# A change to a kernel

A Trainium2 kernel in raw Bass. Each change is traced through the code before it is run; then its result is given, and at the end why.

## The inputs

From the reference program:

~~~python
D_MODEL = 1024
BATCH = 1
SEQ = 512
DEPTH = 1
HEAD_DIM = 64
MIX_WIDTH = D_MODEL
ATTN_WIDTH = MIX_WIDTH // 2
ATTN_Q_HEADS = ATTN_WIDTH // HEAD_DIM
ATTN_KV_HEADS = 2
KV_WIDTH = ATTN_KV_HEADS * HEAD_DIM
WINDOW = 128
ATTN_BLOCK = 128
RWKV_WIDTH = MIX_WIDTH // 4
RWKV_HEADS = RWKV_WIDTH // HEAD_DIM
DECAY_LORA = 64
ICLR_LORA = 64
RWKV_LN_EPS = 64e-5
GLA_VAL_WIDTH = MIX_WIDTH // 4
GLA_HEADS = 4
GLA_VAL_DIM = GLA_VAL_WIDTH // GLA_HEADS
GLA_KEY_WIDTH = GLA_VAL_WIDTH // 2
GLA_KEY_DIM = GLA_KEY_WIDTH // GLA_HEADS
GLA_GATE_LORA = 16
GLA_GATE_NORMALIZER = 16.0
GLA_CHUNK = 64
IN_SPLITS = (ATTN_WIDTH, KV_WIDTH, KV_WIDTH, ATTN_WIDTH,
             3 * RWKV_WIDTH, RWKV_WIDTH,
             GLA_KEY_WIDTH, GLA_KEY_WIDTH, GLA_VAL_WIDTH, GLA_VAL_WIDTH)
IN_WIDTH = 2 * ATTN_WIDTH + 2 * KV_WIDTH + 4 * RWKV_WIDTH + 2 * GLA_KEY_WIDTH + 2 * GLA_VAL_WIDTH
NORM_EPS = 1e-6
DEPTH_2 = 2
N_META = 16
BLOCK_Q = 128
ROPE_THETA = 10000.0
RMS_EPS = 1e-6
def setup_inputs(seed=0):
    out = dict(first_inputs(seed))
    for name, value in second_inputs(seed + 1).items():
        if name != "x":
            out[name + "_2"] = value
    return out
def setup_inputs(seed=0):
    import zlib
    import numpy as np
    out = dict(_drawn_inputs(seed))
    spreads = {}
    factors = {'attn_sinks': 4.357,
     'rwkv_mu_w': 8.0,
     'rwkv_a0': 4.001,
     'rwkv_k_k': 5.165,
     'rwkv_k_a': 2.887,
     'rwkv_ln_w': 3.394,
     'rwkv_ln_b': 4.687,
     'gla_gk_b': 3.448,
     'gla_norm_w': 3.373,
     'da_lambda_q1_2': 8.0,
     'da_subln_2': 3.265,
     'dsa_norm_2': 4.327,
     'dsa_idx_k_norm_2': 5.623,
     'ffn_norm_2': 2.877,
     'ffn_conv_b_2': 2.923}
    for name, (base, spread) in spreads.items():
        noise = np.random.default_rng([zlib.crc32(name.encode()), seed]).standard_normal(out[name].shape)
        drawn = base * np.exp(spread * noise) if base else spread * noise
        out[name] = __import__('jax').numpy.asarray(drawn.astype(out[name].dtype))
    for name, factor in factors.items():
        out[name] = (out[name] * factor).astype(out[name].dtype)
    return out
~~~

## The kernel

This version passes the check below. Parts that the changes do not touch are left out, as marked.

~~~python
import math
from contextlib import ExitStack
import numpy as np
from concourse import mybir
P = 128
D = 1024
KT = D // P
T1 = 512
META = 16
T2 = T1 + META
HALF = T2 // 2
KEEP = META - 4
TK = T2 - KEEP
HALF_K = TK // 2
# ... lines 15 to 17 left out
W_RING = 4
SPLIT = 2
BIG = 1e30
# ... lines 21 to 36 left out
N_OUT = 8
# ... lines 38 to 45 left out
S_DA = S_OUT1 + N_OUT
# ... lines 47 to 54 left out
def build(nc, ins, out_t):
# ... lines 56 to 75 left out
        def link(self, ins):
            self.did(ins)
            self.settle()
    psum = ctx.enter_context(nc.psum_tensor("banks", [P, 8, 512], F32))
# ... lines 80 to 82 left out
    ones = sb("ones", [P, P])
# ... lines 84 to 86 left out
    rs = sb("rs", [P, T2])
# ... lines 88 to 90 left out
    stat2 = sb("stat2", [P, 8])
    nlam = stat2[:, 4:5]
    eps_col = stat2[:, 7:8]
# ... lines 94 to 102 left out
    hn_raw = first.enter_context(nc.sbuf_tensor("hn_raw", [P, KT * (T2 + 1)], F32))
    hn1 = hn_raw[:, 0:KT * T2].rearrange("p (k t) -> p k t", k=KT)
    h1 = hn_raw[:, 0:KT * (T1 + 1)].rearrange("p (k t) -> p k t", k=KT)
# ... lines 106 to 263 left out
    otok = arena2[:, rope_at:rope_at + 5 * D].rearrange("p (n m) -> p n m", n=5)
# ... lines 265 to 278 left out
    KEYS = slice(META, T2)
    LATER = slice(P, T2)
    NL = T2 - P
    k_own, k_rs, k_inv = (prob_more[:, j, KEYS] for j in range(3))
# ... lines 283 to 302 left out
        return prob_flat[:, j, :]
    def dsa_prob(v, c):
        return prob_flat[:, v % 4 * 2 + c, :] if v % 4 < 2 else prob_more[:, (v % 4 - 2) * 2 + c, :]
    w_loaded = [sem(f"w_loaded{r}") for r in range(RING)]
# ... lines 307 to 313 stand in the diff
                   r_prod r_masked r_tokps r_toksb
        r_n0 r_nready r_tps r_tsb r_xps x_upd r_wps r_wsb r_wtsb r_mps r_ups r_usb r_kps r_sps r_ssb r_dps r_dsb r_yps r_ysb
                r_done x1_done
            rope_in rope_read rope_done v_ch v_tr v_tok a_sc a_max a_exp a_prob a_tr a_pt a_pv a_o
            hd_sq hd_sum hd_var hd_std hd_tr o_last_tr o_last_hi o_last hd_done res_done u_evac conv_done silu_done a_ready
            w_hi_done w_split_d w_negated sq_used x_hi o_hi o_split prod_done a_hi_done final_done y_sum
                    i_sc i_relu i_acc sel_done sel_spread q_last""".split()
    scattered = [sem(f"scattered{i}") for i in range(2)]
    S = {n: sem(n) for n in names}
    block = ctx.enter_context(nc.Block())
    def bank(b, n=T1):
        return psum[:, b, 0:n]
    def pair(g, parts=P):
        return psum[0:parts, 2 * (g % 3):2 * (g % 3) + 2, 0:HALF]
    def halves(v):
        return v.rearrange("p (a b) -> p a b", a=2)
    def kept_pair(g):
        return psum[:, 2 * (g % 3):2 * (g % 3) + 2, 0:HALF_K]
# ... lines 332 to 335 left out
    def in_bank(item):
        return bank(item % 8 if item < ALONE else 4 + (item - ALONE) % 2)
# ... lines 338 to 380 left out
    EPS = 1e-6
# ... lines 382 to 393 left out
    IDX_AT = {7: (0, 4), 8: (4, 8), 9: (8, 10), 10: (10, 12), 11: (12, 14), 12: (14, 16)}
    def idx_step(g, k):
        if g not in IDX_AT:
            return None
        first, end = IDX_AT[g]
# ... lines 399 to 433 left out
    def w_turn(n):
        return (n - S_DA) % W_RING, 16 * ((n - S_DA) // W_RING + 1)
    def split_at(n):
        r = w_turn(n)[0]
        return w_hi[:, r, :], w_lo[:, r, :]
    END = (slice(META, META + T1 // 2), slice(META + T1 // 2, T2))
    def tokens(v):
        return slice((0, KEEP, META)[max(0, v - 4)], T2)
# ... lines 442 to 447 left out
    def tensor_block2(pe):
# ... lines 449 to 453 left out
        ALL = ((0, HALF), (HALF, T2))
# ... lines 455 to 463 left out
        def norm_sum(v, parts=ALL):
# ... lines 465 to 467 left out
            last.then_inc(S["norm_sum"], 1)
        def project(s0, groups, v, free, after=None, parts=ALL, between=None, parts_of=None, pair_of=lambda g: g):
            for g in groups:
                w = slot(s0 + g)
                free(g)
                for k in range(KT):
                    if g == 0:
                        pe.wait_ge(S["hn_ready"], hn_base(v) + k + 1)
                    last = both(pair_of(g), w, (hn_hi, hn_lo), k, k, k == 0, k == KT - 1, parts_of(g) if parts_of else parts)
                    if k == KT - 1:
                        last.then_inc(S["slot_used"], 1)
# ... lines 479 to 623 left out
        def da_output():
# ... lines 625 to 632 left out
            for k in range(KT):
                pe.wait_ge(S["o_split"], k + 1)
                for g in range(2):
                    last = both(g, w[g], (o_hi, o_lo), k, k, k == 0, k == KT - 1)
                    if k == KT - 1:
                        last.then_inc(S["slot_used"], 1)
                if k + 2 < KT:
                    output_transposes(k + 2)
        def residual(s0, base, first_free, parts=ALL, first=0):
            for g in range(first, KT):
# ... lines 643 to 651 left out
                last.then_inc(S["slot_used"], 1)
        def residual_read(g, base):
            pe.wait_ge(S["res_done"], base + (7, 8, 6)[g])
        def ffn(i, v, s_up, s_down, base, up_parts=ALL, down_parts=ALL):
# ... lines 656 to 662 left out
            for g in range(KT - i):
# ... lines 664 to 667 left out
                for part in range(3):
# ... lines 669 to 673 left out
                    last.then_inc(S["slot_used"], 1)
                    n += 1
        pe.wait_ge(S["once_act"], 1)
# ... lines 677 to 696 left out
        first_two = [[w.rearrange("p (k m) -> p k m", k=KT) for w in split_at(S_DA + g)] for g in range(2)]
        def weight_rests(k, last):
            for g in range(2):
# ... lines 700 to 703 left out
                if last:
                    ins_.then_inc(S["slot_used"], 1)
        for g in range(2):
            pe.wait_ge(hi_loaded[g], 16)
        for k in range(KT):
            pe.wait_ge(S["hn_ready"], hn_base(2) + k + 1)
# ... lines 710 to 718 left out
        norm_sum(2)
        project(S_DA, range(2, N_DA), 2, da_free, da_after, between=first_da_scores)
        da_scores(2)
        v_transpose(7, 0)
        pe.wait_ge(S["once_dve"], 3)
# ... lines 724 to 729 left out
        def dsa_free(g):
# ... lines 731 to 733 left out
            if g == 7:
                pe.wait_ge(S["once_dve"], 9)
            g -= 3
            if g < G_QI:
                pe.wait_ge(S["once_dve"], 4)
            elif g < G_Q:
                pe.wait_ge(S["rope_read"], 8 + (g - G_QI) // 2 + 1)
            elif g < G_V:
                pe.wait_ge(S["rope_read"], 10 + (g - G_Q) // 2 + 1)
            else:
# ... lines 744 to 750 stand in the diff
            for k in range(KT):
                r = slice(32 * (k % 4), 32 * (k % 4) + 32)
                last = mm(psum[r, 5, 0:NL], wi_w[:, k, :], h[:, k, LATER], start=k < 4, stop=k >= 4)
            last.then_inc(S["once_pe"], 1)
        def index_weights_turned():
            pe.wait_ge(S["once_dve"], 6)
# ... lines 757 to 759 left out
        def index_key_folded():
            pe.wait_ge(S["once_dve"], 7)
            mm(psum[:, 7, 0:T1], fold[:, :], k_own, start=True, stop=True).then_inc(S["once_pe"], 1)
        def index_scores(g, k):
# ... lines 764 to 775 left out
            else:
                for b in range(2):
                    pe.wait_ge(scattered[b], 128 * 5)
                pe.wait_ge(S["once_dve"], 9)
# ... lines 780 to 807 left out
        def last_sum(a):
            pe.wait_ge(S["sq_used"], (KT - 1) * 5 - 1)
            mm(psum[:, 6 + a, 0:T1 // 2], ones[:, :], square_sum(6)[:, END[a]], start=True, stop=False)
            pe.wait_ge(S["norm_sq"], KT * 7 + a)
            mm(psum[:, 6 + a, 0:T1 // 2], ones[:, :], square(6, KT - 1)[:, END[a]], start=False, stop=True).then_inc(S["norm_sum"], 1)
        pe.wait_ge(S["res_done"], 24 + KT - 3)
        w = []
        for a in range(2):
            o = psum[:, 2 * ((KT - 1) % 3) + a, 0:T1 // 2]
            for k in range(FT):
                if a == 0 and k % 8 == 0:
                    w.append(slot(N_SLOTS - 3 + k // 8))
                mm(o, w[k // 8][0][:, k % 8, :], a_hi[:, k, END[a]], start=k == 0, stop=False)
                mm(o, w[k // 8][0][:, k % 8, :], a_lo[:, k, END[a]], start=False, stop=False)
                last = mm(o, w[k // 8][1][:, k % 8, :], a_hi[:, k, END[a]], start=False, stop=k == FT - 1)
                if a == 1 and k == 3:
                    last_sum(0)
            last.then_inc(S["slot_used"], 1)
        last_sum(1)
    def pool_block2(pool):
        g = nc.gpsimd
        def high_load(n):
            if n >= N_SLOTS:
                return
            if n >= S_DA + W_RING:
                pool.wait_ge(S["slot_used"], n - W_RING + 1)
            g.dma_start(split_at(n)[0], ins["weights"][n]).then_inc(hi_loaded[w_turn(n)[0]], 16)
        def low_sum(n):
            if n >= N_SLOTS:
                return
            pool.wait_ge(S["w_negated"], n - S_DA + 1)
            g.dma_start(split_at(n)[1], ins["weights"][n], accum_op=ALU.add).then_inc(lo_summed[w_turn(n)[0]], 16)
        def square_added(k):
            pool.wait_ge(S["norm_sq"], 2 * KT + k + 1)
# ... lines 842 to 852 left out
        pool.wait_ge(S["hn_ready"], 3 * KT)
        for n in range(S_DA, S_DA + W_RING):
            high_load(n)
        for k in range(KT):
            if k % 2 == 0:
                if k == 0:
                    low_sum(S_DA)
                if k < 6:
# ... lines 861 to 871 stand in the diff
            high_load(n + W_RING)
            if n > S_DA:
                low_sum(n + W_RING - 1)
            if n - S_DSA in SUMS_AT:
                rope_sums(SUMS_AT.index(n - S_DSA) + 10)
    def weight_high(act, n):
        if n >= N_SLOTS:
            return
        if n < S_DA:
            act.wait_ge(S["slot_used"], n - SPLIT + 1 if n >= S_SPLIT + SPLIT else S_IN1)
            act.wait_ge(*ring_loaded(n))
            nc.scalar.activation(ring_hi(n), ring_slot(n), ACT.Copy).then_inc(S["w_hi_done"], 1)
            return
        r, count = w_turn(n)
        act.wait_ge(hi_loaded[r], count)
        if n < S_DA + W_RING:
            act.wait_ge(S["slot_used"], S_DA)
        nc.scalar.activation(split_at(n)[1], split_at(n)[0].bitcast(F32), ACT.Copy, scale=-1.0).then_inc(S["w_negated"], 1)
    def act_block2(act, st):
        A = nc.scalar.activation
# ... lines 892 to 894 left out
        def ahead(n):
            weight_high(act, n + W_RING - 1)
        def norm_tile(v, k, gain):
            t = tokens(v)
            if v < 6:
                A(hn_hi[:, k, t], h[:, k, t], ACT.Identity, scale=gain(k)).then_inc(S["x_hi"], 1)
            if k >= 3:
                act.wait_ge(S["sq_used"], (KT - 1) * (v - 2) + k - 2)
            A(square(v, k)[:, t], h[:, k, t], ACT.Square).then_inc(S["norm_sq"], 1)
# ... lines 904 to 912 stand in the diff
                    ahead(s0 + parts * g + part)
                act.wait_ge(S["res_done"], base + g + 1)
                norm_tile(v, g, gain)
# ... lines 916 to 932 left out
        def da_exps(v):
# ... lines 934 to 937 left out
            for c in range(2):
                if hd is None:
                    dst, src = halves(prob(v, c)), psum[:, 2 * c:2 * c + 2, 0:HALF]
                else:
                    dst, src = prob(v, c)[:, 0:keys(n)], psum[:, 2 * (v % 2) + c, 0:keys(n)]
                A(dst, src, ACT.Exp, bias=stat[:, v % 4, c:c + 1], scale=-1.0, accum_out=esum[:, 2 * v + c:2 * v + c + 1]).then_inc(S["a_exp"], 1)
        def da_attention():
# ... lines 945 to 963 left out
            def root(batch, a, b):
                act.wait_ge(S["hd_var"], batch + 1)
                A(oroot[:, a:b], oroot[:, a:b], ACT.Sqrt).then_inc(S["hd_std"], 1)
            def high(j):
                output_high(j, 0, ACT.Identity, scale=stat2[:, 5:6])
# ... lines 969 to 976 left out
            last_high(0, ACT.Identity, scale=stat2[:, 5:6])
# ... lines 978 to 983 left out
        def dsa_exps(v):
            p, n = DSA_UNITS[v]
            for c in range(1 if p is None else 2):
                act.wait_ge(S["a_max"], DA_N + 2 * v + c + 1)
                x = dsa_prob(v, c)[:, 0:T2 if p is None else keys(n)]
                last = A(x, x, ACT.Exp, bias=stat[:, v % 4, c:c + 1], scale=-1.0, accum_out=stat[:, v % 4, 2 + c:3 + c])
            last.then_inc(S["a_exp"], 1)
        def dsa_attention():
# ... lines 992 to 1001 left out
            def high(first, end):
                for p in range(first, end):
# ... lines 1004 to 1013 left out
        def ffn(i, v, s_up):
            t = tokens(v + 1)
# ... lines 1016 to 1027 left out
            product_high(FT - 1)
        act.wait_ge(S["meta_in"], 16)
        for k in range(KT):
            act.wait_ge(S["x1_done"], k + 1)
# ... lines 1032 to 1037 stand in the diff
            return kz[:, m // 2, :]
        for i in range(8):
            if i:
                ahead(S_DA + 2 * i)
# ... lines 1042 to 1044 left out
            ahead(S_DA + 2 * i + 1)
        scatter(7, 3, to_k)
        for g in range(16, N_DA):
# ... lines 1048 to 1050 left out
            ahead(S_DA + g)
        da_attention()
        residual(3, S_DAO, 1, 0, lambda k: col("ffn_norm", k))
        act.dma_start(cosT, ins["cosT"]).then_inc(S["rope_in"], 16)
        act.dma_start(sinT, ins["sinT"]).then_inc(S["rope_in"], 16)
# ... lines 1056 to 1067 stand in the diff
                    dsa_exps(v)
            ahead(S_DSA + g)
            for u in range(*IDX_AT.get(g + 1, (0, 0))):
                act.wait_ge(S["i_sc"], u + 1)
                for c in range(2):
                    if u >= 2:
                        act.wait_ge(S["i_acc"], 2 * (u - 2) + c + 1)
                    A(idx_relu(u, c), idx_bank(u, c), ACT.Relu, scale=0.125).then_inc(S["i_relu"], 1)
# ... lines 1076 to 1078 left out
                    act.dma_start(sel[16 * j:16 * j + 16, 3, :], sel[0:16, 3, :]).then_inc(S["sel_spread"], 16)
            if g > G_V:
                to_tokens(g - G_V - 1)
        to_tokens(7)
# ... lines 1083 to 1101 stand in the diff
        nc.vector.tensor_tensor(ring_lo(n), ring_slot(n), ring_hi(n).bitcast(F32), ALU.subtract).then_inc(S["w_split_d"], 1)
    def vector_block2(ve, st):
        V = nc.vector
        def norm_tile(v, k, gain):
            t = tokens(v)
            if v < 6:
                ve.wait_ge(S["x_hi"], KT * v + k + 1)
                V.scalar_tensor_tensor(out=hn_lo[:, k, t], in0=h[:, k, t], scalar=gain(k), in1=hn_hi[:, k, t].bitcast(F32),
                                       op0=ALU.mult, op1=ALU.subtract).then_inc(S["hn_ready"], 1)
            if k and v > 2:
                ve.wait_ge(S["norm_sq"], KT * v + k + 1)
                if k > 1:
                    ve.wait_ge(S["sq_used"], (KT - 1) * (v - 2) + k - 1)
# ... lines 1115 to 1123 stand in the diff
        def tables_times(f):
            st.did(V.tensor_scalar(cosT, cosT, f, None, ALU.mult))
            st.link(V.tensor_scalar(sinT, sinT, f, None, ALU.mult))
        rs2 = halves(rs[:, :])
        cos2, sin2 = halves(cosT), halves(sinT)
        def rope(i, s0, g):
            ve.wait_ge(S["slot_used"], s0 + g + 2)
# ... lines 1131 to 1150 left out
        def da_values():
# ... lines 1152 to 1155 left out
            for j in range(8):
# ... lines 1157 to 1161 left out
                ve.wait_ge(S["slot_used"], S_DA + 16 + j + 1)
# ... lines 1163 to 1178 left out
        def da_last_queries():
# ... lines 1180 to 1184 left out
            last.then_inc(S["once_dve"], 1)
        def da_soft(v):
            hd, n = DA_UNITS[v]
            ve.wait_ge(S["a_sc"], v + 1)
            if hd is None:
                V.tensor_reduce(stat[:, v % 4, 0:2], psum[:, 0:4, 0:HALF].rearrange("p (c a) t -> p c a t", c=2), AX.XY, ALU.min).then_inc(S["a_max"], 1)
# ... lines 1191 to 1201 left out
        def da_attention():
# ... lines 1203 to 1225 left out
            def scale(hd):
# ... lines 1227 to 1264 left out
        def dsa_soft(v):
# ... lines 1266 to 1269 left out
            if p is None:
                V.tensor_tensor_reduce(out=halves(dsa_prob(v, 0)), in0=psum[:, 2 * (v % 2):2 * (v % 2) + 2, 0:HALF], in1=halves(sel[:, 3, :]),
                                       scale=-0.125, scalar=BIG, op0=ALU.add, op1=ALU.min, accum_out=stat[:, v % 4, 0:1]).then_inc(S["a_max"], 2)
            else:
                bias = sel[:, n - 1, 0:keys(n)] if n else causalf[:, :]
# ... lines 1275 to 1316 left out
        def residual(v, s0, parts, base, gain=None, groups=KT):
            for g in range(groups):
                ve.wait_ge(S["slot_used"], s0 + parts * (g + 1))
                x = h[:, g, tokens(v)]
# ... lines 1321 to 1327 left out
        def ffn(i, v, s_up, s_down, base, gain=None):
# ... lines 1329 to 1331 left out
            t = tokens(v + 1)
# ... lines 1333 to 1336 left out
            for g in range(N_UP):
                n = N_UP * i + g
                ve.wait_ge(S["slot_used"], s_up + g + 1)
                if i == 0:
                    V.tensor_tensor(halves(u_in[:, g % 4, 2:T2 + 2]), pair(g), rs2, ALU.mult).then_inc(S["u_evac"], 1)
                else:
                    V.tensor_tensor(halves(u_in[:, g % 4, KEEP + 2:T2 + 2]), kept_pair(g), halves(rs[:, KEEP:T2]), ALU.mult).then_inc(S["u_evac"], 1)
# ... lines 1344 to 1352 left out
                    ve.wait_ge(S["conv_done"], n + 1)
                    V.tensor_tensor(c, u_c[:, (g - 1) % 4, t], c, ALU.mult).then_inc(S["prod_done"], 1)
                elif g:
# ... lines 1356 to 1364 stand in the diff
                st.did(V.scalar_tensor_tensor(out=y1(g), in0=y1(g), scalar=small[:, 16 + g:17 + g], in1=rs[:, 0:T1], op0=ALU.mult, op1=ALU.mult))
            if 0 < g <= KT:
                ve.wait_ge(S["dve_step"], scaled + g)
# ... lines 1368 to 1370 left out
        ve.wait_ge(S["once_act"], 1)
        st.link(V.tensor_tensor(stat2[:, 4:5], stat2[:, 3:4], stat2[:, 2:3], ALU.subtract))
        st.did(V.tensor_scalar(stat2[:, 4:5], stat2[:, 4:5], -LAMBDA_INIT, None, ALU.add))
        st.link(V.tensor_scalar(stat2[:, 5:6], col("subln"), 1.0 - LAMBDA_INIT, None, ALU.mult))
        norm_scale(2)
        ve.wait_ge(S["rope_in"], 48)
        st.did(V.scalar_tensor_tensor(out=cosT, in0=cosT, scalar=-0.125, in1=rs[:, :], op0=ALU.mult, op1=ALU.mult))
        st.link(V.scalar_tensor_tensor(out=sinT, in0=sinT, scalar=-0.125, in1=rs[:, :], op0=ALU.mult, op1=ALU.mult))
        for i in range(8):
            if i == 4:
                tables_times(-8.0)
            rope(i, S_DA, 2 * i)
            if i == 0:
                V.tensor_tensor(wi_w, wi_w, col("dsa_norm", 0, 8).rearrange("p (k o) -> p k o", o=1).to_broadcast([P, KT, 32]), ALU.mult).then_inc(S["once_dve"], 1)
# ... lines 1385 to 1391 left out
        ve.wait_ge(S["rope_in"], 80)
        ve.wait_ge(S["slot_used"], S_DSA + 1)
        V.tensor_scalar(k_own, bank(0), col("idx_norm"), col("half_sign"), ALU.mult, ALU.mult).then_inc(S["once_dve"], 1)
# ... lines 1395 to 1404 stand in the diff
        V.tensor_tensor(wch[:, LATER], psum[:, 5, 0:NL], rs[:, LATER], ALU.mult).then_inc(S["once_dve"], 1)
        ve.wait_ge(S["once_dve"], 4)
        V.tensor_tensor(k_own, k_own, k_rs, ALU.mult).then_inc(S["once_dve"], 1)
# ... lines 1408 to 1410 left out
        V.tensor_copy(ki2[:, KEYS], bank(7)).then_inc(S["once_dve"], 1)
        for n, w in TILES[1:]:
            last = V.tensor_scalar(wtok[0:w, n - 1, :], psum[0:w, 3, 8 * (n - 1):8 * n], 8.0 ** -0.5, None, ALU.mult)
        last.then_inc(S["once_dve"], 1)
        ve.wait_ge(S["once_dve"], 9)
# ... lines 1416 to 1463 left out
        for j in range(8):
            ve.wait_ge(S["slot_used"], S_DSA + G_V + j + 1)
# ... lines 1466 to 1474 left out
        residual(5, S_DSAO, 1, 16, lambda k: col("ffn_norm", 8 + k))
        ffn(1, 5, S_UP1, S_DOWN1, 24)
        last = KT - 1
# ... lines 1478 to 1488 stand in the diff
                    V.tensor_tensor(h[:, k, END[a]], h[:, k, END[a]], rs[:, END[a]], ALU.mult).then_inc(S["final_done"], 1)
                else:
# ... lines 1491 to 1500 stand in the diff
        sp.dma_start(c_col, ins["c_col"]).then_inc(S["c_in"], 16)
        for k, half in ((0, "x_in"), (4, "x_in_2")):
            sp.dma_start(h[:, k:k + 4, META:T2], ins["xT"][:, k:k + 4, :]).then_inc(S[half], 16)
        for r in range(RING):
            if r == 4:
                sp.dma_start(cols[:, :], ins["columns"]).then_inc(S["params_in"], 16)
            sp.dma_start(ring[:, r, :], ins["weights"][r]).then_inc(w_loaded[r], 16)
        def refill(n):
            if n < S_IN1 + RING1:
                sp.wait_ge(S["slot_used"], n - RING + 1)
            elif n < S_SPLIT + RING1:
                sp.wait_ge(S["slot_used"], n - RING1 + 1)
            else:
                sp.wait_ge(*split_of(n - RING1))
            sp.dma_start(ring_slot(n), ins["weights"][n]).then_inc(ring_loaded(n)[0], 16)
        for n in range(RING, S_IN1):
            refill(n)
        sp.dma_start(lora1, ins["lora1"]).then_inc(S["lora_in"], 16)
        for n in range(S_IN1, S_IN1 + 6):
            refill(n)
        sp.dma_start(lora2, ins["lora2"]).then_inc(S["c_in"], 16)
        sp.dma_start(cond, ins["cond"]).then_inc(S["cond_in"], 16)
        sp.dma_start(ident[:, :], ins["ident"]).then_inc(S["tables_in"], 16)
        sp.dma_start(alibi, ins["alibi"]).then_inc(S["tables_in"], 16)
        for n in range(S_IN1 + 6, S_IN1 + 10):
            refill(n)
        sp.dma_start(h[:, :, 0:META], ins["metaT"]).then_inc(S["meta_in"], 16)
        for dst, name in ((bones, "bones"), (causalf[:, :], "causalf"), (rmask[:, :], "rmask"),
                          (lvlmask[:, :, :], "lvlmask"), (glamask[:, :, :], "glamask"), (diagmask[:, :], "diagmask"), (gblock[:, :], "gblock"),
                          (reset64[:, :], "reset64"), (reset128[:, :], "reset128")):
            sp.dma_start(dst, ins[name]).then_inc(S["consts_in"], 16)
        for n in range(S_IN1 + 10, S_DA):
            refill(n)
            j = n - S_IN1 - 19
            if 0 <= j < N_GATE:
                if j:
                    sp.wait_ge(S["gate_used"], j)
                sp.dma_start(gate_w, ins["gate_w"][j]).then_inc(S["gate_in"], 16)
        def dsa_scatter(i):
            sp.wait_ge(S["rope_done"], i + 1)
            for r in range(4):
                m = 4 * ((i - 8) % 2 if i < 10 else (i - 10) % 4) + r
                dst = (qi_sb if i < 10 else qs if i < 14 else kz)[:, m // 2, :]
                for half, src in enumerate((rope_t(i, 0), rope_t(i, 3))):
                    at = 64 * (m % 2) + 32 * half
                    t = LATER if i < 10 else slice(0, T2)
                    sp.dma_start(dst[at:at + 32, t], src[32 * r:32 * r + 32, t]).then_inc(scattered[i % 2], 16)
# ... lines 1548 to 1554 stand in the diff
                store(a, k, k + 4 - 2 * a)
        sp.wait_ge(S["out_stored"], 16 * 6)
    @block.tensor
    def _(pe):
# ... lines 1559 to 1569 left out
        def norm_sums1():
            for k in range(KT):
                pe.wait_ge(S["norm_sq"], k + 1)
                last = mm(bank(1), ones[:, :], hn1[:, k, 0:T1], start=k == 0, stop=k == KT - 1)
            last.then_inc(S["norm_sum"], 1)
        pe.wait_ge(S["zero_cols"], 1)
        norm_sums1()
        def ada_columns(q):
            pe.wait_ge(S["ada_copied"], q + 1)
            for j in range(4):
                last = mm(psum[:, (6, 7, 3, 2)[q], j:j + 1], ada_row[:, q, j * P:(j + 1) * P], ones[:, 0:1], start=True, stop=True)
            last.then_inc(S["ada_cols"], 1)
        pe.wait_ge(S["c_silu"], 1)
        for q in range(4):
# ... lines 1584 to 1589 left out
            last.then_inc(S["slot_used"], 4)
# ... lines 1591 to 1600 left out
        def in1(item, g, between=None):
            w = split_slot(S_IN1 + g)
            free_bank(item)
            for k in range(KT):
                if g == 1:
                    pe.wait_ge(S["hn_ready"], KT + k + 1)
                last = three(in_bank(item), w, k, h1_hi(k), h1_lo(k), k == 0, k == KT - 1)
                if k == KT - 1:
                    last.then_inc(S["slot_used"], 1)
# ... lines 1610 to 1612 left out
        for k in range(KT):
            pe.wait_ge(S["hn_ready"], k + 1)
            mm(bank(0), w[:, k, :], h1[:, k, 1:T1 + 1], start=k == 0, stop=False)
        pe.wait_ge(S["lora_in"], 16)
# ... lines 1617 to 1619 left out
        last.then_inc(S["slot_used"], 1)
        pe.wait_ge(S["shift_diff"], KT)
        pe.wait_ge(S["lora_scaled"], KT)
# ... lines 1623 to 1628 left out
        pe.wait_ge(S["c_in"], 32)
        for j in range(5):
            free_bank(8 + j)
            mm(bank((8 + j) % 8), lora2[:, j, :], (low if j < 4 else glow), start=True, stop=True).then_inc(S["lora_done"], 1)
# ... lines 1633 to 1789 left out
        for j in range(2):
            pe.wait_ge(S["g_ovar"], 2 + j + 1)
            spread_columns(bank(6 + j), g_cols[:, 8 * j:8 * j + 8]).then_inc(S["g_osum"], 1)
# ... lines 1793 to 1907 left out
        for g in range(N_OUT):
            w = split_slot(S_OUT1 + g)
            for j, k in enumerate(MIX_ORDER):
                if g == 0:
                    pe.wait_ge(S["hn_ready"], 2 * KT + j + 1)
                last = three(bank(OUT_BANKS[g]), w, k, mix_hi(k), mix_lo(k), j == 0, j == KT - 1)
            last.then_inc(S["slot_used"], 1)
            if g == N_OUT - 2:
                pe.wait_ge(S["once_dve"], 1)
                pe.wait_ge(S["norm_sq"], KT + 1)
                mm(psum[:, OUT_BANKS[0], 0:2], ones[:, :], stat2[:, 0:2], start=True, stop=True).then_inc(S["once_pe"], 1)
        pe.wait_ge(S["y_sum"], KT - 2)
        mm(bank(1), ones[:, :], hn1[:, 0, 0:T1], start=True, stop=False)
        pe.wait_ge(S["norm_sq"], 2 * KT)
        mm(bank(1), ones[:, :], hn1[:, KT - 1, 0:T1], start=False, stop=True).then_inc(S["norm_sum"], 1)
        tensor_block2(pe)
    @block.gpsimd
    def _(pool):
# ... lines 1926 to 1937 left out
        pool.wait_ge(S["slot_used"], S_IN1 + N_IN1)
# ... lines 1939 to 1957 left out
    def _(act):
        A = nc.scalar.activation
        st = Steps(act, S["act_step"])
        act.wait_ge(S["c_in"], 16)
        act.wait_ge(S["zero_cols"], 2)
        st.link(A(eps_col, ones[:, 0:1], ACT.Copy, scale=EPS))
        A(c_pad[:, :, 0:1], c_col.rearrange("p (k o) -> p k o", o=1), ACT.Silu).then_inc(S["c_silu"], 1)
        for k in range(KT):
            if k % 4 == 0:
# ... lines 1967 to 1973 stand in the diff
        for k in range(KT):
            act.wait_ge(S["hn_ready"], k + 1)
            A(h1_hi(k), h1[:, k, 1:T1 + 1], ACT.Copy).then_inc(S["x_hi"], 1)
        weight_high(act, S_SPLIT)
        weight_high(act, S_SPLIT + 1)
        def take(item):
            if item == 1:
                act.wait_ge(S["slot_used"], S_SPLIT)
            elif item < 8 and item != 0:
                act.wait_ge(S["slot_used"], S_IN1 + item)
# ... lines 1984 to 1987 left out
            else:
                act.wait_ge(S["slot_used"], S_IN1 + item - 6 + 1)
# ... lines 1990 to 1992 left out
        def ahead(g):
            act.wait_ge(S["slot_used"], S_IN1 + g + 1)
            weight_high(act, S_IN1 + g + SPLIT)
# ... lines 1996 to 2011 left out
        for j in range(2):
            take(8 + j)
            evac(sg[:, j, :], 8 + j, ACT.Sigmoid, bias=col("w0", j)).then_inc(done, 1)
        for j in range(2):
            take(10 + j)
            evac(asig[:, j, :], 10 + j, ACT.Sigmoid, bias=col("a0", j)).then_inc(done, 1)
        take(12)
        evac(gz, 12, ACT.Identity, bias=col("gk_b")).then_inc(done, 1)
        for j in range(4):
# ... lines 2021 to 2023 left out
            if j == 0:
                act.wait_ge(S["g_absz"], 1)
                st.link(A(norm_tmp[:, 0:T1], norm_tmp[:, 0:T1], ACT.Exp))
                A(norm_tmp[:, 0:T1], norm_tmp[:, 0:T1], ACT.Ln, bias=1.0).then_inc(S["g_ln"], 1)
        act.wait_ge(S["v1_trans"], 1)
        A(v1tok, psum[:, 7, 0:512].rearrange("p (a b) -> p a b", a=4), ACT.Copy).then_inc(S["v1_tok"], 1)
        def s1_exp(u):
# ... lines 2031 to 2037 left out
            A(small[:, o + 6:o + 8], small[:, o + 6:o + 8], ACT.Exp).then_inc(S["s1_exp"], 1)
# ... lines 2039 to 2047 left out
        def late(j):
# ... lines 2049 to 2051 left out
            evac(dst, ALONE + j, scale=f).then_inc(done, 1)
        def g_power(lv):
            act.wait_ge(S["g_diff"], lv + 1)
            A(g_e(lv), g_e(lv), ACT.Exp, scale=1.0 / 16).then_inc(S["g_exp"], 1)
        act.wait_ge(S["cond_in"], 16)
        A(cond, cond, ACT.Silu).then_inc(S["c_silu"], 1)
# ... lines 2058 to 2072 left out
        A(g_d[:, 1, :], g_d[:, 1, :], ACT.Exp, scale=1.0 / 16).then_inc(S["g_exp"], 1)
        A(g_d[:, 0, :], g_b, ACT.Exp, scale=1.0 / 16).then_inc(S["g_exp"], 1)
# ... lines 2075 to 2087 left out
        A(r_dec, sg, ACT.Copy, scale=-math.exp(-0.5)).then_inc(S["r_pointwise"], 1)
        act.wait_ge(S["r_inputs"], 1)
        A(r_e[:, E_DOWN], r_b, ACT.Exp, scale=-1.0)
        A(r_e[:, E_UP], r_b, ACT.Exp).then_inc(S["r_pointwise"], 1)
# ... lines 2092 to 2097 left out
        A(r_cols[:, 0:16], r_cols[:, 0:16], ACT.Sqrt).then_inc(S["r_pointwise"], 1)
        act.wait_ge(S["r_inputs"], 3)
        A(r_e[:, E_DEC], r_dec, ACT.Exp).then_inc(S["r_pointwise"], 1)
# ... lines 2101 to 2106 left out
        for j in range(2):
            act.wait_ge(S["g_ovar"], j + 1)
            A(g_cols[:, 8 * j:8 * j + 8], g_cols[:, 8 * j:8 * j + 8], ACT.Sqrt).then_inc(S["g_osq"], 1)
# ... lines 2110 to 2125 left out
        for i in range(2):
            act.wait_ge(S["r_wps"], 2 + 2 * i + 2)
            r_copy(r_wt, i, 1, scale=-1.0).then_inc(S["r_wsb"], 1)
# ... lines 2129 to 2143 left out
        for i in range(2):
            act.wait_ge(S["r_norm_dve"], i + 3)
            A(r_cols[:, 16 + 8 * i:24 + 8 * i], r_cols[:, 16 + 8 * i:24 + 8 * i], ACT.Sqrt).then_inc(S["r_norm_act"], 1)
# ... lines 2147 to 2152 left out
        for g in range(N_OUT):
            act.wait_ge(S["slot_used"], S_OUT1 + g + 1)
            if g + SPLIT < N_OUT:
                weight_high(act, S_OUT1 + g + SPLIT)
            if g < N_OUT - 1:
                A(y1(g), bank(OUT_BANKS[g]), ACT.Copy)
            A(hn1[:, g, 0:T1], bank(OUT_BANKS[g]), ACT.Square).then_inc(S["norm_sq"], 1)
# ... lines 2160 to 2172 stand in the diff
        V = nc.vector
# ... lines 2174 to 2183 stand in the diff
        ve.wait_ge(S["params_in"], 16)
        for q in range(4):
            k = 2 * q
            ve.wait_ge(S["ada_cols"], q + 1)
            st.link(V.tensor_tensor(ada[:, 4 * q:4 * q + 4], psum[:, (6, 7, 3, 2)[q], 0:4], col("ada_b", 4 * q, 4), ALU.add))
            st.link(V.scalar_tensor_tensor(out=small[:, 8 + k:10 + k], in0=ada[:, 4 * q + 2:4 * q + 4], scalar=1.0, in1=col("norm_pre", k, 2), op0=ALU.add, op1=ALU.mult))
            for j in range(2):
                V.tensor_scalar(h1[:, k + j, 1:T1 + 1], h1[:, k + j, 1:T1 + 1], small[:, 8 + k + j:9 + k + j], ada[:, 4 * q + j:4 * q + j + 1],
                                ALU.mult, ALU.add).then_inc(S["hn_ready"], 1)
            if q:
                ve.wait_ge(S["hn_ready"], k)
                for j in (k - 2, k - 1):
                    V.tensor_tensor(zb_d(j), h1[:, j, 0:T1], h1[:, j, 1:T1 + 1], ALU.subtract).then_inc(S["shift_diff"], 1)
        ve.wait_ge(S["hn_ready"], KT)
        for k in range(KT - 2, KT):
            V.tensor_tensor(zb_d(k), h1[:, k, 0:T1], h1[:, k, 1:T1 + 1], ALU.subtract).then_inc(S["shift_diff"], 1)
        ve.wait_ge(S["lora_in"], 16)
        for k in range(KT):
            V.tensor_scalar(loraW[:, k, 0:64], loraW[:, k, 0:64], col("mu_w", k), None, ALU.mult)
            V.tensor_scalar(loraW[:, k, 64:P], loraW[:, k, 64:P], col("mu_a", k), None, ALU.mult).then_inc(S["lora_scaled"], 1)
        weight_low(ve, S_SPLIT)
        ve.wait_ge(S["slot_used"], S_SPLIT)
        ve.wait_ge(S["shift_diff"], KT)
        for k in range(KT):
            ve.wait_ge(S["x_hi"], k + 1)
            V.tensor_tensor(h1_lo(k), h1[:, k, 1:T1 + 1], h1_hi(k).bitcast(F32), ALU.subtract).then_inc(S["hn_ready"], 1)
# ... lines 2210 to 2216 left out
        def gate_sum(j):
            ve.wait_ge(S["c_silu"], 2)
            ve.wait_ge(S["gate_in"], 16 * (j + 1))
            if j:
                ve.wait_ge(S["gate_used"], j)
            V.tensor_tensor_reduce(out=gate_w, in0=gate_w, in1=cond, scale=1.0, scalar=0.0,
                                   op0=ALU.mult, op1=ALU.add, accum_out=ada[:, N_ADA + j:N_ADA + j + 1]).then_inc(S["gate_used"], 1)
# ... lines 2224 to 2226 left out
        V.scalar_tensor_tensor(out=norm_tmp[:, 0:T1], in0=gz, scalar=-1.0, in1=gz, op0=ALU.mult, op1=ALU.min).then_inc(S["g_absz"], 1)
        weight_low(ve, S_IN1 + 7 + SPLIT)
        ve.wait_ge(S["g_ln"], 1)
        st.link(V.scalar_tensor_tensor(out=gz, in0=gz, scalar=0.0, in1=norm_tmp[:, 0:T1], op0=ALU.min, op1=ALU.subtract))
# ... lines 2231 to 2349 left out
        V.reciprocal(r_cols[:, 0:16], r_cols[:, 0:16]).then_inc(S["r_inputs"], 1)
# ... lines 2351 to 2436 left out
            V.tensor_tensor(mix_lo(k), mix[:, k, :], mix_hi(k).bitcast(F32), ALU.subtract).then_inc(S["hn_ready"], 1)
# ... lines 2438 to 2617 left out
~~~

## The check

Each version is built for the chip and then run in the instruction-level simulator with its race detector on. The run must end, and the outputs must be finite and agree with the reference within bounds. A version can fail by a data race, a semaphore race, a deadlock, NaN or inf, wrong values, a read of memory that it has not written, or a refusal by the build. The simulator fills memory that was never written with NaN and refuses most reads of bytes that still belong to an earlier tile.

## Change 1, to the kernel above

~~~diff
--- before.py
+++ after.py
@@ -307,7 +307,7 @@
     hi_loaded = [sem(f"hi_loaded{r}") for r in range(W_RING)]
     lo_summed = [sem(f"lo_summed{r}") for r in range(W_RING)]
     names = """once_dve once_pe once_act r_sums r_pointwise r_inputs r_norm_pe r_norm_dve r_norm_act slot_used params_in x_in consts_in meta_in out_stored dve_step act_step
-        c_in c_silu x_in_2 cond_in ada_copied ada_cols lora_in gate_in gate_used norm_sq norm_sum norm_var norm_std hn_ready shift_diff lora_scaled
+        c_in c_silu x_in_2 cond_in ada_copied ada_cols lora_in gate_in gate_used norm_sq norm_sum  norm_std hn_ready shift_diff lora_scaled
         lora_done in1_evac zeroed zero_cols
         s1_scores s1_soft s1_exp s1_prob s1_trans s1_pt s1_pv s1_out v1_trans v1_tok
         g_absz g_ln g_cum g_diff tables_in g_exp g_lvl g_score g_taken g_zero g_tr g_trc g_qk g_sc g_sd g_ops g_ost g_osq g_osum g_ovar g_done
@@ -744,7 +744,7 @@
                 pe.wait_ge(S["v_ch"], 8 + g + (g == N_DSA - 4) - G_V + 1)
         def index_key_sums():
             pe.wait_ge(S["once_act"], 2)
-            pe.wait_ge(S["norm_var"], 5)
+            pe.wait_ge(S["norm_std"], 5)
             mm(psum[:, 6, 0:T1], ones[:, :], prob1(0)[:, KEYS], start=True, stop=True).then_inc(S["once_pe"], 1)
         def index_weights():
             pe.wait_ge(S["once_dve"], 2)
@@ -861,11 +861,11 @@
                     low_sum(S_DA + 1 + k // 2)
             if k:
                 square_added(k)
-        pool.wait_ge(S["norm_var"], 3)
+        pool.wait_ge(S["norm_std"], 3)
         g.memset(da_qlast, 0.0).then_inc(S["zeroed"], 1)
         for n in range(S_DA, N_SLOTS):
             if n == S_DSA + 6:
-                pool.wait_ge(S["norm_var"], 5)
+                pool.wait_ge(S["norm_std"], 5)
                 g.memset(qlast, 0.0).then_inc(S["zeroed"], 1)
             if n == S_DSAO:
                 output_rests(8)
@@ -904,9 +904,8 @@
         def norm_root(v):
             act.wait_ge(S["norm_sum"], v + 1)
             r = halves(rs[:, tokens(v)])
-            A(r, psum[:, 6:8, 0:HALF if v < 5 else HALF_K], ACT.Sqrt, scale=1.0 / D, bias=eps_col).then_inc(S["norm_std"], 1)
-            if v == 2:
-                A(stat2[:, 6:7], ones[:, 0:1], ACT.Exp)
+            st.link(A(r, psum[:, 6:8, 0:HALF if v < 5 else HALF_K], ACT.Ln, scale=1.0 / D, bias=eps_col))
+            A(r, r, ACT.Exp, scale=-0.5).then_inc(S["norm_std"], 1)
         def residual(v, s0, parts, base, gain=None, groups=KT):
             for g in range(groups):
                 for part in range(parts):
@@ -1032,6 +1031,7 @@
             norm_tile(2, k, lambda k: col("da_norm", k))
             if k == 3:
                 weight_high(act, S_DA + W_RING - 1)
+        A(stat2[:, 6:7], ones[:, 0:1], ACT.Ln)
         def to_plain_q(m):
             return qs[:, m // 2, :]
         def to_k(m):
@@ -1056,12 +1056,14 @@
         ffn(0, 3, S_UP0)
         residual(4, S_DOWN0, 3, 8, lambda k: col("dsa_norm", k))
         ahead(S_DSA)
+        A(stat2[:, 6:7], ones[:, 0:1], ACT.Ln)
         act.wait_ge(S["slot_used"], S_DSA + 1)
         A(prob1(0)[:, KEYS], bank(0), ACT.Square).then_inc(S["once_act"], 1)
         norm_root(4)
         ahead(S_DSA + 1)
         act.wait_ge(S["once_dve"], 5)
-        A(k_inv, k_inv, ACT.Sqrt).then_inc(S["once_act"], 1)
+        st.link(A(k_inv, k_inv, ACT.Ln, bias=eps_col))
+        A(k_inv, k_inv, ACT.Exp, scale=-0.5).then_inc(S["once_act"], 1)
         for g in range(2, N_DSA):
             if g == N_DSA - 1:
                 for v in range(2):
@@ -1083,19 +1085,22 @@
         dsa_attention()
         residual(5, S_DSAO, 1, 16, lambda k: col("ffn_norm", 8 + k))
         ffn(1, 5, S_UP1)
-        A(stat2[:, 6:7], ones[:, 0:1], ACT.Sqrt)
+        A(stat2[:, 6:7], ones[:, 0:1], ACT.Ln)
         residual(6, S_DOWN1, 3, 24, groups=KT - 1)
         for k in range(KT - 1):
             A(h[:, k, META:T2], h[:, k, META:T2], ACT.Identity, scale=col("final_norm", k)).then_inc(S["x_hi"], 1)
         act.wait_ge(S["sq_used"], (KT - 1) * 4 + KT - 3)
         def last_root(a):
             act.wait_ge(S["norm_sum"], 7 + a)
-            A(rs[:, END[a]], psum[:, 6 + a, 0:T1 // 2], ACT.Sqrt, scale=1.0 / D, bias=eps_col).then_inc(S["norm_std"], 1)
+            r = rs[:, END[a]]
+            st.link(A(r, psum[:, 6 + a, 0:T1 // 2], ACT.Ln, scale=1.0 / D, bias=eps_col))
+            A(r, r, ACT.Exp, scale=-0.5).then_inc(S["norm_std"], 1)
         for a in range(2):
             act.wait_ge(S["res_done"], 24 + KT + a)
             A(square(6, KT - 1)[:, END[a]], h[:, KT - 1, END[a]], ACT.Square).then_inc(S["norm_sq"], 1)
             if a == 0:
                 last_root(0)
+                A(stat2[:, 6:7], ones[:, 0:1], ACT.Ln)
         last_root(1)
     def weight_low(ve, n):
         ve.wait_ge(S["w_hi_done"], n - S_SPLIT + 1)
@@ -1115,9 +1120,6 @@
                 V.tensor_tensor(square_sum(v)[:, t], square_sum(v)[:, t], square(v, k)[:, t], ALU.add).then_inc(S["sq_used"], 1)
         def norm_scale(v):
             ve.wait_ge(S["norm_std"], v + 1)
-            r = rs[:, tokens(v)]
-            V.reciprocal(r, r).then_inc(S["norm_var"], 1)
-            ve.wait_ge(S["norm_var"], v + 1)
         def scale_tables():
             st.did(V.tensor_tensor(cosT, cosT, rs[:, :], ALU.mult))
             st.link(V.tensor_tensor(sinT, sinT, rs[:, :], ALU.mult))
@@ -1356,9 +1358,11 @@
                     product_rest(g // 2 - 1)
             product_rest(FT - 1)
             residual(v + 1, s_down, 3, base, gain, KT - i)
+        ve.wait_ge(S["slot_used"], S_DA)
+        for n in range(S_DA, S_DA + W_RING - 1):
+            ve.wait_ge(hi_loaded[w_turn(n)[0]], 16)
+            V.tensor_scalar(split_at(n)[1], split_at(n)[0].bitcast(F32), -1.0, None, ALU.mult).then_inc(S["w_negated"], 1)
         ve.wait_ge(S["norm_std"], 2)
-        V.reciprocal(rs[:, 0:T1], rs[:, 0:T1]).then_inc(S["norm_var"], 1)
-        ve.wait_ge(S["norm_var"], 2)
         scaled = st.n
         for g in range(KT + 2):
             if g < KT:
@@ -1395,10 +1399,8 @@
         st.link(V.tensor_tensor(k_rs, rs[:, KEYS], rs[:, KEYS], ALU.mult))
         scale_tables()
         ve.wait_ge(S["once_pe"], 2)
-        st.link(V.scalar_tensor_tensor(out=k_inv, in0=bank(6), scalar=1.0 / P, in1=k_rs, op0=ALU.mult, op1=ALU.mult))
-        V.tensor_scalar(k_inv, k_inv, EPS, None, ALU.add).then_inc(S["once_dve"], 1)
+        V.scalar_tensor_tensor(out=k_inv, in0=bank(6), scalar=1.0 / P, in1=k_rs, op0=ALU.mult, op1=ALU.mult).then_inc(S["once_dve"], 1)
         ve.wait_ge(S["once_act"], 3)
-        st.link(V.reciprocal(k_inv, k_inv))
         st.did(V.tensor_tensor(k_rs[0:64], cosT[0:64, KEYS], k_inv[0:64], ALU.mult))
         st.link(V.tensor_tensor(k_rs[64:P], sinT[64:P, KEYS], k_inv[64:P], ALU.mult))
         ve.wait_ge(S["once_pe"], 3)
@@ -1478,11 +1480,8 @@
         def last_residual(a):
             ve.wait_ge(S["slot_used"], N_SLOTS - 2 + a)
             V.tensor_tensor(h[:, last, END[a]], h[:, last, END[a]], psum[:, 2 * (last % 3) + a, 0:T1 // 2], ALU.add).then_inc(S["res_done"], 1)
-        def last_inverse(a):
+        def final(a, tiles):
             ve.wait_ge(S["norm_std"], 7 + a)
-            V.reciprocal(rs[:, END[a]], rs[:, END[a]]).then_inc(S["final_done"], 1)
-        def final(a, tiles):
-            ve.wait_ge(S["final_done"], a * (KT + 1) + 1)
             for k in tiles:
                 if k < KT - 1:
                     ve.wait_ge(S["x_hi"], KT * 6 + k + 1)
@@ -1491,10 +1490,8 @@
                     V.scalar_tensor_tensor(out=h[:, k, END[a]], in0=h[:, k, END[a]], scalar=col("final_norm", k), in1=rs[:, END[a]],
                                            op0=ALU.mult, op1=ALU.mult).then_inc(S["final_done"], 1)
         last_residual(0)
-        last_inverse(0)
         final(0, range(KT))
         last_residual(1)
-        last_inverse(1)
         final(1, range(KT))
     @block.sync
     def _(sp):
@@ -1548,7 +1545,7 @@
         for i in range(8, 18):
             dsa_scatter(i)
         def store(a, k, end):
-            sp.wait_ge(S["final_done"], (KT + 1) * a + 1 + end)
+            sp.wait_ge(S["final_done"], KT * a + end)
             sp.dma_start(out_t[:, k:end, END[a].start - META:END[a].stop - META], h[:, k:end, END[a]]).then_inc(S["out_stored"], 16)
         for a in range(2):
             for k in range(0, KT, 4 - 2 * a):
@@ -1967,7 +1964,8 @@
                 act.wait_ge(S["x_in_2" if k else "x_in"], 16)
             A(hn1[:, k, 0:T1], h[:, k, META:T2], ACT.Square).then_inc(S["norm_sq"], 1)
         act.wait_ge(S["norm_sum"], 1)
-        A(rs[:, 0:T1], bank(1), ACT.Sqrt, scale=1.0 / D, bias=eps_col).then_inc(S["norm_std"], 1)
+        st.link(A(rs[:, 0:T1], bank(1), ACT.Ln, scale=1.0 / D, bias=eps_col))
+        A(rs[:, 0:T1], rs[:, 0:T1], ACT.Exp, scale=-0.5).then_inc(S["norm_std"], 1)
         for q in range(4):
             act.wait_ge(S["slot_used"], 4 * q + 4)
             A(ada_row[:, q, :], psum[:, 2 + q, :], ACT.Copy).then_inc(S["ada_copied"], 1)
@@ -2160,13 +2158,11 @@
             if g == N_OUT - 2:
                 act.wait_ge(S["once_pe"], 1)
                 A(stat2[:, 2:4], psum[:, OUT_BANKS[0], 0:2], ACT.Exp).then_inc(S["once_act"], 1)
-                A(stat2[:, 6:7], ones[:, 0:1], ACT.Sqrt)
+                A(stat2[:, 6:7], ones[:, 0:1], ACT.Ln)
         A(y1(N_OUT - 1), bank(OUT_BANKS[N_OUT - 1]), ACT.Copy)
-        weight_high(act, S_DA)
         act.wait_ge(S["norm_sum"], 2)
-        A(rs[:, 0:T1], bank(1), ACT.Sqrt, scale=1.0 / D, bias=eps_col).then_inc(S["norm_std"], 1)
-        for n in range(S_DA + 1, S_DA + W_RING - 1):
-            weight_high(act, n)
+        st.link(A(rs[:, 0:T1], bank(1), ACT.Ln, scale=1.0 / D, bias=eps_col))
+        A(rs[:, 0:T1], rs[:, 0:T1], ACT.Exp, scale=-0.5).then_inc(S["norm_std"], 1)
         act_block2(act, st)
     @block.vector
     def _(ve):
@@ -2174,10 +2170,9 @@
         st = Steps(ve, S["dve_step"])
         V.memset(ones[:, :], 1.0).then_inc(S["zero_cols"], 1)
         V.memset(c_pad, 0.0).then_inc(S["zero_cols"], 1)
+        ve.wait_ge(S["norm_sum"], 1)
+        V.memset(h1[:, :, 0:1], 0.0)
         ve.wait_ge(S["norm_std"], 1)
-        V.memset(h1[:, :, 0:1], 0.0)
-        V.reciprocal(rs[:, 0:T1], rs[:, 0:T1]).then_inc(S["norm_var"], 1)
-        ve.wait_ge(S["norm_var"], 1)
         for k in range(KT):
             st.did(V.tensor_tensor(h1[:, k, 1:T1 + 1], h[:, k, META:T2], rs[:, 0:T1], ALU.mult))
         st.settle()
~~~

### Trace

1. The diff, hunk by hunk.
 - `norm_var` leaves the semaphore names.
 - PE `index_key_sums`: wait moves from `norm_var` 5 to `norm_std` 5 (bank 6).
 - Pool: waits 3 and 5 move to `norm_std` (before `da_qlast` and `qlast`).
 - `norm_root`: Sqrt becomes linked Ln, then Exp with scale -0.5, on `rs`; the Exp warm-up goes.
 - Warm-ups on `stat2[:, 6:7]` become Ln, and some are added.
 - `k_inv`: Ln/Exp on ACT; the vector add of EPS and the reciprocal go.
 - `last_root`: Ln/Exp per half of `rs`.
 - `norm_scale`, `last_inverse` and the second-norm reciprocal go; `final` waits on `norm_std`.
 - Vector takes over the negation of weights `S_DA`..`S_DA+2` (`w_lo`, `w_negated`); ACT drops them.
 - `store` thresholds become `KT * a + end`.
 - First norm: Ln/Exp; the h1 memset moves to after `norm_sum` 1.

2. Counts of `norm_std`. Increments: first norm 1, output norm 2, `norm_root(2)` 3, `norm_root(3)` 4, `norm_root(4)` 5, `norm_root(5)` 6, `last_root(0)` 7, `last_root(1)` 8. Each sits on the Exp only, so one per norm. Waits: 1, 2, `v + 1`, 3, 5 and `7 + a`. All agree. No printed line still uses `norm_var`.

3. The arithmetic. Ln computes ln(sum/D + eps), and Exp with scale -0.5 gives the inverse root. The Trainium skill states that ACTIVATE computes func(scale*in + bias), so scale and bias land inside the Ln. `eps_col` is written by the linked `A(eps_col, ones[:, 0:1], ACT.Copy, scale=EPS)` before the first norm. The arguments are positive, so Ln meets no negative. The Exp reads what the Ln wrote on the same engine; `st.link` does `self.did(ins)` and `self.settle()`, which orders them. `st` reaches `act_block2` as an argument. Values hold.

4. `k_inv`. Vector writes `bank(6)/P * k_rs` with `once_dve`, one increment as before (formerly on the EPS add). ACT waits for `once_dve` 5, does Ln with `bias=eps_col` and EPS 1e-6, then Exp with `once_act`: 1 for lambda, 2 for the square, 3 here. Vector waits for `once_act` 3 before reading `k_inv`. The removed reciprocal's link protected only itself. The same quantity arrives.

5. Does PE overwrite bank 6 too early in `index_key_sums`? Bank 6 is read by `norm_root(4)`'s Ln. `norm_std` 5 is incremented by the Exp, which follows the linked Ln, so the read is over.

6. Pool's `da_qlast` memset formerly followed a vector instruction; now it follows ACT. Are earlier vector accesses still ordered? The chain is: vector's last `hn_ready` for v=2, PE `pe.wait_ge(S["hn_ready"], hn_base(2) + k + 1)` for all eight k, `norm_sum(2)` afterwards, ACT's wait on `norm_sum` 3, `norm_std` 3. Everything on vector up to its last `hn_lo` is covered; what lies between that and the old reciprocal is two links and a did on `stat2` columns. For `qlast`, `norm_sum(4)` likewise implies the earlier residual tiles. This closes.

7. The moved negation. Vector: `ve.wait_ge(S["slot_used"], S_DA)`, then for rings 0, 1, 2 `hi_loaded` 16, `tensor_scalar` by -1.0 into `split_at(n)[1]`, `w_negated` 1, 2, 3. ACT's `weight_high(act, S_DA + W_RING - 1)` at k == 3 supplies 4, and `ahead` the rest. Can ACT's increment meet a wait meant for vector's? Before it, ACT executes `act.wait_ge(S["x1_done"], k + 1)` with k = 3. The x1 loop on vector comes after the three negations and itself waits on `dve_step, scaled + g`; the Trainium skill calls the VectorE queue strict FIFO and says the next vector op starts only after the pipe empties unless not held. The `dve_step` waits count later vector work, so the three increments precede x1_done 4 as far as the in-order queue goes. The line that increments x1_done is left out; its name and place tie it to that loop. No semaphore race follows.

8. Deadlock there? Pool issues all four `high_load`s after `hn_ready` 24, before any `low_sum`, and for n < S_DA+4 with no `slot_used` wait. Those 24 come from vector's mix tiles, before this code. `slot_used` S_DA comes from PE's last output group, before PE's wait on `y_sum`; `once_dve` 1, which PE needs at g = 6, is also waited on in the old order. `hi_loaded[r]` reaches 32 only after `slot_used` S_DA+1 or later, which needs `lo_summed` and thus these negations, so no later load overwrites w_hi early.

9. Does the earlier write of `w_lo` 1 and 2 hit something live? ACT formerly wrote them after `norm_sum` 2, though ring 0 before it, and `weight_high` itself demands only `slot_used` S_DA for all of them. Vector carries the same guard. The address of `w_lo` is left out; no printed line places rings 1 and 2 over hn1 or y1. The operand form is legal: an fp32 bitcast input and the same output type vector already writes in `weight_low`; negation is exact. Pool's accumulate waits on `w_negated`.

10. The h1 memset. h1 shares `hn_raw` with the squares hn1. The memset now runs after `norm_sum` 1, incremented by PE's last matmul over hn1, so reads are done and ACT's squares precede through `norm_sq`. Column 0 is later read by `zb_d(0)`; the `st.settle()` after the eight scalings waits on later vector instructions, so the memset has landed. ACT's Ln/Exp touch only `rs`, bank 1 and `eps_col`. Sound.

11. The end. `final_done` now has 8 increments per half. `store(0, 0, 4)` waits 4, `store(0, 4, 8)` waits 8; a = 1 waits 10, 12, 14, 16. Six stores give 96, the awaited 16 * 6. `final(a)` reads h[:, 7] written by `last_residual(a)`: ACT waits `res_done` 32 + a, squares, PE sums, `norm_std` 7 + a, so that write is ordered. `rs[:, END[1]]` is disjoint from END[0].

12. WAW of the warm-ups on `stat2[:, 6:7]`. A linked Ln lies between each neighbouring pair: second norm, `norm_root(2)` and `(3)`, `(4)` and `(5)`, and `last_root(0)`. Vector uses columns 0 to 5 and eps_col is 7, so the bytes are disjoint.

13. Forecast. The riskiest new access is vector's write of `w_lo` with two engines now feeding `w_negated`; it is closed by `ve.wait_ge(S["slot_used"], S_DA)` and by ACT's `x1_done` wait. Unseen placement of `w_lo` leaves some doubt, but no printed line shows a fault, so a pass is expected.

Verdict before the run: it passes the check (chance of passing: 84 in 100).

### Result

The version passed the check.

## Why change 1 passed

A near version deadlocked:

~~~text
DeadlockException: Deadlock detected!
simulate(): machine quiescent with 5 timeline(s) still parked — deadlock:
  Core 0: SP is stuck at I-277 (DMACopy, kernel.py:1549): final_done (Sem247) is 16 and must be >= 18. Everything found on this core that adds to it has run; DVE I-20023 (TensorScalarPtr, kernel.py:1490) is the last in program order.
  Core 0: PE is stuck at I-20032 (EventSemaphore, just after kernel.py:812): barrier_Pool_Activation_PE_DVE_SP_release (Sem97) is 0 and must be >= 1. PL I-20039 (EventSemaphore) would add 4, but comes 1 instruction after I-20038, where PL is stuck.
[cut]
~~~

From that version to this one:

~~~diff
--- before.py
+++ after.py
@@ -1546,5 +1546,5 @@
             dsa_scatter(i)
         def store(a, k, end):
-            sp.wait_ge(S["final_done"], (KT + 1) * a + 1 + end)
+            sp.wait_ge(S["final_done"], KT * a + end)
             sp.dma_start(out_t[:, k:end, END[a].start - META:END[a].stop - META], h[:, k:end, END[a]]).then_inc(S["out_stored"], 16)
         for a in range(2):
~~~

The easiest break was the count on `final_done`. The change removes `last_inverse`, whose `V.reciprocal(...)` added one increment per half, and both its calls. Each `final` now adds only its eight, one per tile, so the two halves total 16.

`store` was retuned to match: `sp.wait_ge(S["final_done"], KT * a + end)` asks for 4 and 8 in the first half, then 10, 12, 14 and 16. The last wait meets the last increment exactly, and each threshold equals the number of tiles finished up to that store.

The near version kept `(KT + 1) * a + 1 + end`, which asks for 5, 9, 12, 14, 16 and 18. Its message shows SP at `DMACopy` with "final_done (Sem247) is 16 and must be >= 18", after everything that adds to it had run. That 18 is 9 + 1 + 8, the final store's old threshold. PE is parked behind at a barrier. In the kernel before the change the old formula was right because each reciprocal supplied the extra increment.

The rule comes from the code and the message: a wait above the total of all increments never ends. The simulator's pass says nothing of the chip.

The trace in hindsight. Step 11 decided it: eight increments per half, thresholds 4, 8, 10, 12, 14, 16, and six stores giving 96 on `out_stored`. That is exactly the line that separates the near version. Some details are false, and they do not bear on the verdict. Step 8 says that the 24 increments of `hn_ready` come from vector's mix tiles, but the printed code gives eight to the `h1` scalings and eight to `h1_lo`, so only the last eight are the mix tiles'. Step 1 says that `norm_scale` goes, but only its reciprocal and the wait on it go, and its wait on `norm_std` stays. Step 13 named the `w_lo` writes as riskiest; the pass settles that doubt in the simulator, including the unseen placement of `w_lo` and the order of vector's three `w_negated` increments before ACT's. Steps 2 and 12 rested on calls to `norm_root` that are left out (only `norm_root(4)` is printed), step 7 on the unseen `x1_done` increment, and step 8 on unseen `lo_summed` waits.

To carry over. When a change deletes an instruction that incremented a semaphore, recount the total and re-derive every threshold on that semaphore, including waits on other engines such as the output stores.
